# A change to a kernel

A Trainium2 kernel in Tile. Each change is traced through the code before it is run; then its result is given, and at the end why.

## The inputs

From the reference program:

~~~python
D_MODEL = 1024
BATCH = 1
SEQ = 4096
DEPTH = 1
HEAD_DIM = 64
SB_HEADS = 8
SW_HEADS = 8
SW_KV_HEADS = 2
SB_WIDTH = SB_HEADS * HEAD_DIM
SW_WIDTH = SW_HEADS * HEAD_DIM
SW_KV_WIDTH = SW_KV_HEADS * HEAD_DIM
MIX_WIDTH = SB_WIDTH + SW_WIDTH
WINDOW = 128
BLOCK = 128
RMS_EPS = 1e-6
NEG_INF = -1e30
IN_SPLIT_SIZES = (SB_WIDTH, SB_WIDTH, SB_WIDTH, SB_WIDTH, SW_WIDTH, SW_KV_WIDTH, SW_KV_WIDTH, SW_WIDTH)
IN_WIDTH = 4 * SB_WIDTH + 2 * SW_WIDTH + 2 * SW_KV_WIDTH
kernel_name = "hymba_stickbreak_swa_sink_adaln"
_drawn_inputs = setup_inputs
def setup_inputs(seed: int = 0) -> dict:
    key = jax.random.key(seed)
    ks = jax.random.split(key, 11)
    D = D_MODEL
    x = jax.random.normal(ks[0], (BATCH, SEQ, D), jnp.float32)
    c = jax.random.normal(ks[1], (BATCH, D), jnp.float32)
    w_ada = jax.random.normal(ks[2], (DEPTH, D, 3 * D), jnp.float32) * (0.5 * D ** -0.5)
    b_ada = jax.random.normal(ks[3], (DEPTH, 3 * D), jnp.float32) * 0.01
    norm_g = 1.0 + 0.01 * jax.random.normal(ks[4], (DEPTH, D), jnp.float32)
    w_in = jax.random.normal(ks[5], (DEPTH, D, IN_WIDTH), jnp.float32) * (D ** -0.5)
    sinks = jax.random.normal(ks[6], (DEPTH, SW_HEADS), jnp.float32) * 0.5
    w_out = jax.random.normal(ks[7], (DEPTH, MIX_WIDTH, D), jnp.float32) * (MIX_WIDTH ** -0.5)
    final_g = 1.0 + 0.01 * jax.random.normal(ks[8], (D,), jnp.float32)
    return {"x": x, "c": c, "w_ada": w_ada, "b_ada": b_ada, "norm_g": norm_g,
            "w_in": w_in, "sinks": sinks, "w_out": w_out, "final_g": final_g}
def setup_inputs(seed=0):
    import zlib
    import numpy as np
    out = dict(_drawn_inputs(seed))
    spreads = {}
    factors = {'b_ada': 8.0, 'norm_g': 8.0, 'sinks': 200.0, 'final_g': 200.0}
    for name, (base, spread) in spreads.items():
        noise = np.random.default_rng([zlib.crc32(name.encode()), seed]).standard_normal(out[name].shape)
        drawn = base * np.exp(spread * noise) if base else spread * noise
        out[name] = __import__('jax').numpy.asarray(drawn.astype(out[name].dtype))
    for name, factor in factors.items():
        out[name] = (out[name] * factor).astype(out[name].dtype)
    return out
~~~

## The kernel

This version passes the check below. Parts that the changes do not touch are left out, as marked.

~~~python
from contextlib import ExitStack
import concourse.bass as bass
import concourse.tile as tile
from concourse import mybir
from concourse._compat import with_exitstack
F32 = mybir.dt.float32
F16 = mybir.dt.float16
BF16 = mybir.dt.bfloat16
I32 = mybir.dt.int32
U8 = mybir.dt.uint8
AF = mybir.ActivationFunctionType
ALU = mybir.AluOpType
PSUM = bass.MemoryType.PSUM
DRAM = bass.MemoryType.DRAM
D = 1024
KD = D // 128
NCH = 26
VCH = (8, 9, 10, 11, 21)
SBQ, SBK, SBV, SBG, SWQ, SWK, SWV, SWG = 0, 4, 8, 12, 16, 20, 21, 22
T = 512
NB = T // 128
EPS = 1e-6
HS = 16.0
WS = 1024.0
PROJ = 1.0 / (HS * WS)
YS = 1.0 / 16.0
OUTS = 1.0 / (YS * WS)
NEG = -1e30
OORD = (4, 5, 6, 7, 0, 1, 2, 3)
TICK = 5200.0
LAG, LAG2, TAIL = 8000.0, 3000.0, 2500.0
PASSES = ((0, 0), (0, 1), (1, 0))
REACH = 64
class Ring:
    def __init__(self, pool, n):
        self.pool, self.n, self.at = pool, n, {}
    def tile(self, shape, dtype, tag=None, name=None):
        if tag is None:
            return self.pool.tile(shape, dtype, name=name)
        i = self.at.get(tag, 0)
        self.at[tag] = i + 1
        return self.pool.tile(shape, dtype, tag=f"{tag}{i % self.n}", name=name)
class Kern:
    def __init__(self, tc, x, c, w_ada, b_ada, norm_g, w_in, sinks, w_out, final_g, out):
        self.tc, self.nc = tc, tc.nc
        self.x, self.c, self.w_ada, self.b_ada, self.norm_g = x[0], c, w_ada[0], b_ada, norm_g
        self.w_in, self.sinks, self.w_out, self.final_g, self.out = w_in[0], sinks, w_out[0], final_g, out[0]
        self.S = self.x.shape[0]
        self.NS = self.S // T
        self.general = False
    def open_const(self, ctx):
        tc, nc = self.tc, self.nc
        p = ctx.enter_context(tc.tile_pool(name="const", bufs=1))
        self.const = p
        d = ctx.enter_context(tc.tile_pool(name="dram", bufs=1, space=DRAM))
        self.wsc = {i: d.tile([128, KD, 2, 128], F16, name=f"wsc{i}") for i in range(NCH) if i not in VCH}
        self.ident = p.tile([128, 128], F32, name="ident")
        self.wo = p.tile([128, KD, 2, D], F16, name="wo")
        self.wv = p.tile([128, KD, 2, 640], F16, name="wv")
        self.bias = p.tile([128, 256], BF16, name="bias")
        self.d1 = p.tile([128, 4, 128 + REACH], U8, name="d1")
        self.ones = p.tile([128, 1], F32, name="ones")
        self.arow = d.tile([1, D], F32, name="arow")
        self.srow = d.tile([1, D], F32, name="srow")
        self.a16 = p.tile([128, KD], F32, name="a16")
        self.s16 = p.tile([128, KD], F32, name="s16")
        self.sink = p.tile([128, 8], F32, name="sink")
        self.nsink = p.tile([128, 8], F32, name="nsink")
        self.mh = p.tile([128, 1], F32, name="mh")
        self.alive = p.tile([128, 4], F32, name="alive")
    def open_work(self, ctx, sfx, bufs):
        self.P = {}
        for nm, n in bufs.items():
            kw = dict(space=PSUM) if nm in ("mm", "z", "pv") else {}
            self.P[nm] = Ring(ctx.enter_context(self.tc.tile_pool(name=nm + sfx, bufs=1, **kw)), n)
    def f32t(self):
        return self.P["f"].tile([128, D], F32, tag="f", name="f")
    def mm(self):
        return self.P["mm"].tile([128, 512], F32, tag="mm", name="mm")
    def setup_small(self):
        nc = self.nc
        P = self.P
        rows = P["f"].tile([40, 128], F32, tag="f", name="rows")
# ... lines 84 to 94 left out
        col = self.const.tile([128, 40], F32, name="col")
        nc.vector.tensor_copy(col, ps[:, 0:40])
        cond = self.const.tile([128, KD], F32, name="cond")
        nc.scalar.activation(cond, col[:, 0:8], AF.Sigmoid)
        nc.vector.tensor_tensor(out=cond, in0=cond, in1=col[:, 0:8], op=ALU.mult)
        self.col, self.cond = col, cond
    def mod_part(self, which, k, st):
        nc = self.nc
        acc = self.acc0
        ck = self.cond[:, k:k + 1]
        if k == 0:
            nc.vector.tensor_scalar(out=acc, in0=st, scalar1=ck, scalar2=None, op0=ALU.mult)
        else:
            nc.vector.scalar_tensor_tensor(out=acc, in0=st, scalar=ck, in1=acc, op0=ALU.mult, op1=ALU.add)
    def mod_load(self, which, k, st):
        self.nc.sync.dma_start(out=st, in_=self.w_ada[k * 128:(k + 1) * 128, which * D:(which + 1) * D])
    def bc(self, name):
        return self.P["bc"].tile([128, D], F32, tag="bc", name=name)
    def mod_cols(self, which):
        nc = self.nc
        ps = self.P["pv"].tile([128, 512], F32, tag="pv", name="modps")
        for j in range(KD):
            nc.tensor.matmul(out=ps[:, j:j + 1], lhsT=self.acc0[:, j * 128:(j + 1) * 128], rhs=self.ones[:, 0:1],
                             start=True, stop=True)
        mod = self.const.tile([128, KD], F32, name=f"mod{which}")
        o = 16 + which * KD
        nc.vector.tensor_tensor(out=mod, in0=ps[:, 0:KD], in1=self.col[:, o:o + KD], op=ALU.add)
        return mod
    def setup_x0(self):
        nc = self.nc
        stage = self.wo.rearrange("p m e n -> p m (e n)").bitcast(F32)
# ... lines 126 to 129 left out
        xT = self.P["hT"].tile([128, KD, T], F32, tag="hT", name="xT")
        hT = self.new_hT(0)
# ... lines 132 to 134 left out
        for k in range(KD):
            self.mod_part(1, k, stage[:, k])
            self.mod_load(0, k, stage[:, k])
        for b in range(2, NB):
            self.x_norm(xs[b], hT[:, b, 0])
        self.run_later(9)
        scale = self.mod_cols(1)
        nc.vector.tensor_scalar(out=self.a16, in0=scale, scalar1=1.0, scalar2=HS, op0=ALU.add, op1=ALU.mult)
        nc.vector.tensor_tensor(out=self.a16, in0=self.a16, in1=self.col[:, 8:16], op=ALU.mult)
        for k in range(KD):
            ps = self.mm()
            for b in range(NB):
                nc.tensor.transpose(ps[:, b * 128:(b + 1) * 128], xs[b][:, k * 128:(k + 1) * 128], self.ident)
            nc.scalar.activation(xT[:, k, :], ps, AF.Identity, scale=self.a16[:, k:k + 1])
        self.stage_load()
        self.stage_load()
        self.stage_load()
        for k in range(KD):
            self.mod_part(0, k, stage[:, k])
        shift = self.mod_cols(0)
        self.stage_split()
        nc.vector.tensor_scalar(out=self.s16, in0=shift, scalar1=HS, scalar2=None, op0=ALU.mult)
        self.spare = xT
        for k in range(KD):
            xk = xT[:, k, :].rearrange("p (b t) -> p b t", t=128)
            nc.scalar.activation(hT[:, :, 0, k, :], xk, AF.Identity, bias=self.s16[:, k:k + 1])
            nc.vector.scalar_tensor_tensor(out=hT[:, :, 1, k, :], in0=xk, scalar=self.s16[:, k:k + 1],
                                           in1=hT[:, :, 0, k, :], op0=ALU.add, op1=ALU.subtract)
        for row, col in ((self.arow, self.a16), (self.srow, self.s16)):
            nc.sync.dma_start(out=row.rearrange("o (k p) -> p (o k)", p=128), in_=col)
    def new_hT(self, s):
        self.hT[s] = self.P["hT"].tile([128, NB, 2, KD, 128], F16, tag="hT", name="hT")
        return self.hT[s]
    def setup_masks(self):
        nc = self.nc
        nc.sync.dma_start(out=self.sink, in_=self.sinks.to_broadcast([128, 8]))
        nc.vector.tensor_scalar(out=self.nsink, in0=self.sink, scalar1=-1.0, scalar2=None, op0=ALU.mult)
        rel = self.P["nb"].tile([128, 256], F32, tag="nb", name="rel")
        nc.gpsimd.iota(rel, pattern=[[-1, 256]], base=128, channel_multiplier=1,
                       allow_small_or_imprecise_dtypes=True)
        nc.vector.tensor_scalar(out=self.bias, in0=rel, scalar1=-1.0, scalar2=None, op0=ALU.mult)
        nc.gpsimd.affine_select(out=self.bias, in_=self.bias, pattern=[[-1, 256]], compare_op=ALU.is_ge,
                                fill=NEG, base=128, channel_multiplier=1)
        nc.gpsimd.affine_select(out=self.bias, in_=self.bias, pattern=[[1, 256]], compare_op=ALU.is_ge,
                                fill=NEG, base=-1, channel_multiplier=-1)
        self.stick_ends(self.d1, REACH)
    def stick_ends(self, out, reach):
        nc = self.nc
        d1 = self.P["beta"].tile([128, 4, 128 + reach], F32, tag="beta", name="d1f")
        nc.gpsimd.memset(d1, 1.0)
        nc.gpsimd.affine_select(out=d1, in_=d1, pattern=[[0, 4], [1, 128 + reach]], compare_op=ALU.is_ge,
                                fill=0.0, base=-reach, channel_multiplier=-1)
        nc.vector.tensor_copy(out, d1)
    def setup_wo_items(self):
        nc = self.nc
        st, seen = {}, set()
        def load(i):
            if i >= 2 * KD or i in seen:
                return
            seen.add(i)
            t = st[i] = self.spare.rearrange("p (a b) t -> p a (b t)", b=2)[:, i % 4, :]
            if i < KD:
                self.mod_load(2, i, t)
            else:
                nc.sync.dma_start(out=t, in_=self.w_out[(i - KD) * 128:(i - KD + 1) * 128, :])
        def gates(i):
            self.mod_part(2, i, st.pop(i))
        def bcast():
            gb = st["gb"] = self.acc0
            for k in range(KD):
                sl = gb[:, k * 128:(k + 1) * 128]
                nc.vector.scalar_tensor_tensor(out=sl, in0=self.ident, scalar=self.col[:, 32 + k:33 + k], in1=sl,
                                               op0=ALU.mult, op1=ALU.add)
            ones = self.f32t()[:, 0:128]
            nc.vector.memset(ones, 1.0)
            self.later(5, lambda: spread(ones))
        def spread(ones):
            gb = st["gb"]
            pss = [self.mm(), self.mm()]
            for n in range(2):
                nc.tensor.matmul(out=pss[n], lhsT=ones, rhs=gb[:, n * 512:(n + 1) * 512], start=True, stop=True)
            for n in range(2):
                nc.vector.tensor_scalar(out=gb[:, n * 512:(n + 1) * 512], in0=pss[n], scalar1=WS, scalar2=None,
                                        op0=ALU.mult)
        def wo(i):
            t = st.pop(i)
            m = i - KD
            nc.vector.tensor_tensor(out=t, in0=t, in1=st["gb"], op=ALU.mult)
            self.later(2, lambda: halves(t, m))
        def halves(t, m):
            nc.scalar.activation(self.wo[:, m, 0, :], t, AF.Copy)
            nc.gpsimd.tensor_tensor(out=self.wo[:, m, 1, :], in0=t, in1=self.wo[:, m, 0, :], op=ALU.subtract)
        def first():
            for i in range(3):
                load(i)
        def step(i):
            load(i + 3 if i < KD else i + 2)
            gates(i) if i < KD else wo(i)
        out = [(0.0, first)] + [(0.0, lambda i=i: step(i)) for i in range(KD)] + [(0.0, bcast)]
        out += [(0.0, lambda: None)] * 3 + [(0.0, lambda i=i: step(i)) for i in range(KD, 2 * KD)]
        return out
    def stage_load(self):
        if self.spos[0] < len(self.sorder):
            c = self.sorder[self.spos[0]]
            self.spos[0] += 1
            st = self.f32t().rearrange("p (k n) -> p k n", n=128)
            self.nc.sync.dma_start(out=st, in_=self.w_in[:, c * 128:(c + 1) * 128].rearrange("(k p) n -> p k n", p=128))
            self.staged.append(st)
    def stage_split(self):
        nc = self.nc
        if self.spos[1] >= self.spos[0]:
            return
        c = self.sorder[self.spos[1]]
        self.spos[1] += 1
        st = self.staged.pop(0)
        if SBV <= c < SBV + 4:
            dst = self.wv[:, :, :, (c - SBV) * 128:(c - SBV + 1) * 128]
        elif c == SWV:
            dst = self.wv[:, :, :, 512:640]
        else:
            dst = self.wq[(0, c)] = self.P["w"].tile([128, KD, 2, 128], F16, tag="w", name="w")
        nc.scalar.activation(dst[:, :, 0, :], st, AF.Copy, scale=WS)
        nc.vector.scalar_tensor_tensor(out=dst[:, :, 1, :], in0=st, scalar=WS, in1=dst[:, :, 0, :],
                                       op0=ALU.mult, op1=ALU.subtract)
        if c not in VCH:
            self.later(4, lambda: nc.sync.dma_start(out=self.wsc[c][:], in_=dst))
    def w_prefetch(self, s, c):
        t = self.wq[(s, c)] = self.P["w"].tile([128, KD, 2, 128], F16, tag="w", name="w")
        self.nc.scalar.dma_start(out=t, in_=self.wsc[c][:])
    def load_fg(self):
        self.fg = self.bc("fg")
        self.nc.sync.dma_start(out=self.fg, in_=self.final_g.unsqueeze(0).to_broadcast([128, D]))
    def load_mod(self):
        self.ab, self.sb = self.bc("ab"), self.bc("sb")
        self.nc.sync.dma_start(out=self.ab, in_=self.arow.to_broadcast([128, D]))
        self.nc.sync.dma_start(out=self.sb, in_=self.srow.to_broadcast([128, D]))
    def rinv(self, ssq):
        nc = self.nc
        r = self.P["sm"].tile([128, 1], F32, tag="r", name="r")
        nc.gpsimd.tensor_scalar(out=r, in0=ssq, scalar1=1.0 / D, scalar2=EPS, op0=ALU.mult, op1=ALU.add)
        nc.gpsimd.tensor_tensor(out=r, in0=r, in1=self.mh, op=ALU.pow)
        return r
    def x_load(self, src):
        xt = self.f32t()
        self.nc.sync.dma_start(out=xt, in_=src)
        return xt
    def ssq(self, xt, junk):
        junk = junk.rearrange("p k t -> p (k t)").bitcast(BF16)
        ssq = self.P["sm"].tile([128, 1], F32, tag="ssq", name="ssq")
        self.nc.scalar.activation(junk, xt, AF.Square, accum_out=ssq)
        return self.rinv(ssq)
    def x_norm(self, xt, junk):
        r = self.ssq(xt, junk)
        self.later(2, lambda: self.nc.vector.tensor_scalar(out=xt, in0=xt, scalar1=r, scalar2=None, op0=ALU.mult))
    def later(self, n, fn):
        if self.general:
            fn()
        else:
            self.deferred.append([n, fn])
    def run_later(self, n=1):
        todo = self.deferred
        self.deferred = []
        for d in todo:
            d[0] -= n
            if d[0] <= 0:
                d[1]()
            else:
                self.deferred.append(d)
    def x_items(self, s, row0):
        nc = self.nc
        st = {}
        def load(b):
            if b == 0:
                self.load_mod()
            st[b] = self.x_load(self.x[bass.ds(row0 + b * 128, 128), :])
        def norm(b):
            xt = st[b]
            r = self.ssq(xt, self.hT[s][:, b, 0])
            self.later(2, lambda: modulate(xt, r))
        def modulate(xt, r):
            nc.vector.scalar_tensor_tensor(out=xt, in0=xt, scalar=r, in1=self.ab, op0=ALU.mult, op1=ALU.mult)
            nc.gpsimd.tensor_tensor(out=xt, in0=xt, in1=self.sb, op=ALU.add)
        def split(b):
            xt = st.pop(b)
            hl = self.P["hl"].tile([128, 2, D], F16, tag="hl", name="hl")
            nc.scalar.activation(hl[:, 0], xt, AF.Copy)
            nc.gpsimd.tensor_tensor(out=hl[:, 1], in0=xt, in1=hl[:, 0], op=ALU.subtract)
            self.later(5, lambda: transpose(b, hl))
        def transpose(b, hl):
            for e in range(2):
                nc.sync.dma_start_transpose(out=self.hT[s][:, b, e], in_=hl[:, e, :])
        return [[(0.0, lambda f=f, b=b: f(b)) for f in (load, norm, split)] for b in range(NB)]
    def chunk_items(self, s, c, evac):
        nc = self.nc
        st = {}
        items = []
        def part(k0):
            if k0 == 0:
                st["ps"] = self.mm()
                self.advance_w(s)
            elif k0 == 4 and s == 0 and self.spos[1] < 13:
                self.advance_w(s)
            w, hT, ps = self.wq[(s, c)], self.hT[s], st["ps"]
            for k in range(k0, k0 + 2):
                for i, (a, b) in enumerate(PASSES):
                    nc.tensor.matmul(out=ps, lhsT=w[:, k, a, :], rhs=hT[:, :, b, k, :],
                                     start=(k == 0 and i == 0), stop=(k == KD - 1 and i == 2))
            if k0 == KD - 2:
                evac(ps)
                del self.wq[(s, c)]
        for k0 in range(0, KD, 2):
            items.append((1300.0, lambda k0=k0: part(k0)))
        return items
    def split_heads(self, ps, dst, scale=(PROJ, PROJ)):
        nc = self.nc
        a, b = scale
        nc.scalar.activation(dst[0:64, 0], ps[0:64], AF.Copy, scale=a)
        nc.scalar.activation(dst[64:128, 1], ps[64:128], AF.Copy, scale=b)
        nc.vector.scalar_tensor_tensor(out=dst[64:128, 0], in0=ps[0:64], scalar=a, in1=dst[0:64, 0],
                                       op0=ALU.mult, op1=ALU.subtract)
        nc.vector.scalar_tensor_tensor(out=dst[0:64, 1], in0=ps[64:128], scalar=b, in1=dst[64:128, 1],
                                       op0=ALU.mult, op1=ALU.subtract)
    def evac_q(self, s, pair):
        def f(ps):
            nc = self.nc
            t = self.P["q"].tile([128, 2, 2, T], F16, tag="q", name="q")
            h = 2 * (pair - 4)
            self.split_heads(ps, t[:, 0], (PROJ, PROJ) if pair < 4 else (PROJ * 2.0 ** (h - 2), PROJ * 2.0 ** (h - 1)))
            self.later(1, lambda: turn(t))
            self.q[(s, pair)] = t
        def turn(t):
            for a, b in ((0, 64), (64, 0)):
                self.nc.scalar.dma_start(out=t[a:a + 64, 1], in_=t[b:b + 64, 0])
        return f
    def evac_k(self, s, pair, pool):
        def f(ps):
            t = self.P[pool].tile([128, 2, T], F16, tag=pool, name=pool)
            self.split_heads(ps, t)
            self.k[(s, pair)] = t
        return f
    def evac_g(self, s, pair):
        def f(ps):
            nc = self.nc
            t = self.P["gs"].tile([128, T], F32, tag="gs", name="gs")
            nc.scalar.activation(t, ps, AF.Sigmoid, scale=PROJ)
            nc.vector.scalar_tensor_tensor(out=t, in0=ps, scalar=PROJ * YS / WS, in1=t, op0=ALU.mult, op1=ALU.mult)
            self.g[(s, pair)] = t
        return f
    def v_items(self, s, blk0):
        nc = self.nc
        st = {}
        def evac(ps, tb, cols):
            if tb not in st:
                st[tb] = self.v[blk0 + tb] = self.P["v"].tile([128, 2, 640], F16, tag="v", name="v")
            else:
                self.vready.add(blk0 + tb)
            t = st[tb]
            nc.scalar.activation(t[:, 0, cols], ps, AF.Copy, scale=PROJ)
            nc.vector.scalar_tensor_tensor(out=t[:, 1, cols], in0=ps, scalar=PROJ, in1=t[:, 0, cols],
                                           op0=ALU.mult, op1=ALU.subtract)
        def part(tb, k0):
            if k0 == 0:
                st["ps"] = self.mm()
            hT, ps = self.hT[s], st["ps"]
            for k in range(k0, k0 + 2):
                for i, (b, a) in enumerate(PASSES):
                    nc.tensor.matmul(out=ps, lhsT=hT[:, tb, b, k, :], rhs=self.wv[:, k, a, 0:512],
                                     start=(k == 0 and i == 0), stop=(k == KD - 1 and i == 2))
            if k0 == KD - 2:
                evac(ps, tb, slice(0, 512))
        def shared(tb):
            hT = self.hT[s]
            if tb == 0:
                st["sw"] = self.mm()
            ps = st["sw"][:, tb * 128:(tb + 1) * 128]
            for k in range(KD):
                for i, (b, a) in enumerate(PASSES):
                    nc.tensor.matmul(out=ps, lhsT=hT[:, tb, b, k, :], rhs=self.wv[:, k, a, 512:640],
                                     start=(k == 0 and i == 0), stop=(k == KD - 1 and i == 2))
            if tb == NB - 1:
                for b in range(NB):
                    evac(st["sw"][:, b * 128:(b + 1) * 128], b, slice(512, 640))
        items = []
        for tb in range(NB):
            items.append([(1300.0, lambda tb=tb, k0=k0: part(tb, k0)) for k0 in range(0, KD, 2)])
        items.append([(1350.0, lambda tb=tb: shared(tb)) for tb in range(NB)])
        return items
    def att_s1(self, s, pair, g, st):
        nc = self.nc
        P = self.P
# ... lines 425 to 427 left out
        kp = self.kp[4 if sw else pair]
        z = P["z"].tile([128, 4, 256], F32, tag="z", name="z")
        k0 = 0 if sw or self.general else 128 - REACH
        W = 256 - k0
# ... lines 432 to 451 left out
        if not sw:
            nb = P["nb"].tile([128, 4, W], F32, tag="nb", name="nb")
            be = P["beta"].tile([128, 4, W], F32, tag="beta", name="beta")
# ... lines 455 to 471 left out
        else:
            sp = P["nb"].tile([128, 4, 256], F32, tag="nb", name="sp")
            p = P["beta"].tile([128, 4, 256], F32, tag="beta", name="p")
            nm = P["sm"].tile([128, 4], F32, tag="nm", name="nm")
            sm = P["sm"].tile([128, 4], F32, tag="smm", name="smm")
            es = P["sm"].tile([128, 4], F32, tag="es", name="es")
# ... lines 478 to 503 left out
    def split_w(self, st):
        nc = self.nc
        w, k0 = st["w32"], st["k0"]
        t = st["w"] = self.P["w16"].tile([128, 2, D], F16, tag="w16", name="w16")
        t4 = t.rearrange("p e (u n) -> p e u n", n=256)
        hi, lo = t4[:, 0, :, k0:256], t4[:, 1, :, k0:256]
        if k0:
            nc.gpsimd.memset(t4[:, :, :, 0:k0], 0.0)
        nc.scalar.activation(hi, w, AF.Copy, scale=WS)
        nc.vector.scalar_tensor_tensor(out=lo, in0=w, scalar=WS, in1=hi, op0=ALU.mult, op1=ALU.subtract)
    def att_s2(self, st):
        wT = st["wT"] = self.P["wT"].tile([128, 2, KD, 128], F16, tag="wT", name="wT")
        for e in range(2):
            self.nc.sync.dma_start_transpose(out=wT[:, e], in_=st["w"][:, e, :])
    def att_s3(self, s, pair, g, st, blk0):
        nc = self.nc
        sw = pair >= 4
        wT = st["wT"].rearrange("p e (h c) n -> p e h (c n)", h=2)
        pv = self.P["pv"].tile([128, 256], F32, tag="pv", name="pv")
# ... lines 523 to 531 left out
        cols = slice(g * 256, (g + 1) * 256)
        if self.general and not sw:
            nc.vector.tensor_copy(self.acc[:, pair, cols], pv)
            return
        self.gate(s, pair, g, pv)
    def gate(self, s, pair, g, pv):
        nc = self.nc
        if g == 0:
            self.yT[(s, pair)] = self.P["yT"].tile([128, 2, T], F16, tag="yT", name="yT")
        y = self.yT[(s, pair)]
        cols = slice(g * 256, (g + 1) * 256)
        y32 = self.g[(s, pair)][:, cols]
        nc.vector.tensor_tensor(out=y32, in0=pv, in1=y32, op=ALU.mult)
        nc.vector.tensor_copy(y[:, 0, cols], y32)
        nc.gpsimd.tensor_tensor(out=y[:, 1, cols], in0=y32, in1=y[:, 0, cols], op=ALU.subtract)
    def o_items(self, s, tb, row0):
        nc = self.nc
        st = {}
        items = []
        rows = bass.ds(row0 + tb * 128, 128)
        def norm(xt):
            if self.general or s + 2 >= self.NS:
                junk = self.hT[s if self.general else self.NS][:, tb, 0]
            else:
                junk = self.f32t().bitcast(F16)[:, 0:D].rearrange("p (k t) -> p k t", t=128)
            r = self.ssq(xt, junk)
            self.later(2, lambda: store(xt, r))
        def store(xt, r):
            nc.vector.scalar_tensor_tensor(out=xt, in0=xt, scalar=r, in1=self.fg, op0=ALU.mult, op1=ALU.mult)
            nc.sync.dma_start(out=self.out[rows, :], in_=xt)
        def part(n, ms):
            if n == 0 and ms[0] == OORD[0]:
                st["x"] = self.f32t()
                nc.sync.dma_start(out=st["x"], in_=self.x[rows, :])
            if ms[0] == OORD[0]:
                st[n] = self.mm()
            ps = st[n]
            for m in ms:
                y = self.yT[(s, m)]
                for i, (a, b) in enumerate(PASSES):
                    nc.tensor.matmul(out=ps, lhsT=y[:, a, tb * 128:(tb + 1) * 128],
                                     rhs=self.wo[:, m, b, n * 512:(n + 1) * 512],
                                     start=(m == OORD[0] and i == 0), stop=(m == OORD[-1] and i == 2))
            if ms[-1] == OORD[-1]:
                xt = st["x"]
                sl = slice(n * 512, (n + 1) * 512)
                nc.vector.scalar_tensor_tensor(out=xt[:, sl], in0=ps, scalar=OUTS, in1=xt[:, sl],
                                               op0=ALU.mult, op1=ALU.add)
# ... lines 580 to 582 left out
        for n in range(2):
            groups = [OORD[0:2], OORD[2:4], OORD[4:6], OORD[6:7], OORD[7:8]]
            items.append([(650.0 * len(ms), lambda n=n, ms=ms: part(n, ms)) for ms in groups])
        return items
    def o_block(self, s, tb, row0):
        return [it for half in self.o_items(s, tb, row0) for it in half]
    def advance_w(self, s):
        if s == 0 and self.spos[1] < len(self.sorder):
            self.stage_load()
            self.stage_split()
        elif s != "G" and self.wpos < len(self.worder):
            self.w_prefetch(*self.worder[self.wpos])
            self.wpos += 1
    def main(self):
        nc = self.nc
        NS = self.NS
        self.hT, self.q, self.k, self.g, self.v, self.yT, self.wq = {}, {}, {}, {}, {}, {}, {}
        self.kp = [self.P["kp"].tile([128, 2, 128], F16, name=f"kp{i}") for i in range(5)]
        order = [SWK, SWG, SWG + 1, SWG + 2, SWQ, SWQ + 1, SWG + 3, SWQ + 2, SWQ + 3]
        for p in range(4):
            order += [SBK + p, SBQ + p, SBG + p]
        self.worder = [(s, c) for s in range(1, NS) for c in order]
        self.sorder = [SWK, SWG, SWG + 1, SWG + 2, SBV, SWQ, SBV + 1, SWQ + 1, SBV + 2, SWG + 3, SBV + 3, SWV] + order[7:]
        self.spos, self.staged = [0, 0], []
        self.wpos = 0
        self.vready, self.deferred = {-1}, []
        self.acc0 = self.bc("acc0")
        self.setup_small()
        self.setup_masks()
        for i in range(5):
            nc.gpsimd.memset(self.kp[i], 0.0)
        v0 = self.P["v"].tile([128, 2, 640], F16, tag="v", name="v")
        nc.gpsimd.memset(v0, 0.0)
        self.v[-1] = v0
        self.setup_x0()
        self.stage_load()
        self.stage_split()
        fill = []
        ticks = []
        self.groups = []
        extra = self.setup_wo_items()
        beat = [0]
        def add(items, after=-1):
            for ns, f in items:
                fill.append((ns, f, after))
                beat[0] += 1
                if extra and beat[0] >= 4 and beat[0] % 5 in (0, 2):
                    fill.append((0.0, extra.pop(0)[1], -1))
        def pair_groups(s, pair):
            for g in range(2):
                self.groups.append((len(fill), s, pair, g))
        last_group = {}
        for s in range(NS):
            xi = self.x_items(s + 1, (s + 1) * T) if s + 1 < NS else []
            xat = {}
            when = ((2, 4, 6, 8), (3, 5, 7, 9), (4, 6, 8, 10)) if s else ((0, 2, 4, 6), (1, 3, 5, 7), (2, 4, 6, 8))
            for b, its in enumerate(xi):
                for i, it in enumerate(its):
                    xat.setdefault(when[i][b], []).append(it)
            unit = [0]
            def step(items, after=-1):
                add(items, after)
                if s:
                    add(xat.get(unit[0], []))
                unit[0] += 1
            if s:
                add([(0.0, lambda s=s: self.new_hT(s + 1))])
            step(self.chunk_items(s, SWK, self.evac_k(s, 4, "ksw")))
            for p in range(3):
                step(self.chunk_items(s, SWG + p, self.evac_g(s, 4 + p)))
            vi = self.v_items(s, s * NB)
            step(self.chunk_items(s, SWQ, self.evac_q(s, 4)))
            pair_groups(s, 4)
            nv = 5 if s else 3
            vo = [0, 1, 4, 2, 3]
            for i in vo[:nv]:
                step(vi[i])
            for p in range(1, 4):
                if p == 2:
                    add(self.chunk_items(s, SWG + 3, self.evac_g(s, 7)))
                step(self.chunk_items(s, SWQ + p, self.evac_q(s, 4 + p)))
                pair_groups(s, 4 + p)
                if s > 0 and p == 1:
                    add([(0.0, self.load_fg)])
                if s > 0:
                    add(self.o_block(s - 1, p - 1, (s - 1) * T), last_group[s - 1])
                elif p < 3:
                    add(vi[vo[2 + p]])
            if s > 0:
                add(self.o_block(s - 1, 3, (s - 1) * T), last_group[s - 1])
            for p in range(4):
                if s == 0 and p == 0:
                    assert not extra, len(extra)
                    add([(0.0, lambda: self.new_hT(1))])
                chunks = [self.chunk_items(s, SBK + p, self.evac_k(s, p, "ksb")),
                          self.chunk_items(s, SBQ + p, self.evac_q(s, p)),
                          self.chunk_items(s, SBG + p, self.evac_g(s, p))]
                for j, ch in enumerate(chunks):
                    for it in ch:
                        add([it])
                    if s == 0:
                        add(xat.get(3 * p + j, []))
                pair_groups(s, p)
            assert not extra
            last_group[s] = len(self.groups) - 1
        add([(0.0, self.load_fg)])
        for t0 in range(0, NB, 2):
            halves = [h for tb in (t0, t0 + 1) for h in self.o_items(NS - 1, tb, (NS - 1) * T)]
            for h in halves:
                add(h[:-1], len(self.groups) - 3)
            for h in halves:
                add(h[-1:], len(self.groups) - 2 + t0 // 2)
        G = self.groups
        state = [dict() for _ in G]
        nt = 2 * len(G) + 4
        done_s3 = [-1]
        def run_tick(t):
            g = t // 2
            if t % 2 == 0:
                if g < len(G):
                    _, s, p, gg = G[g]
                    self.att_s1(s, p, gg, state[g])
                return
            if g >= 2:
                _, s, p, gg = G[g - 2]
# ... lines 708 to 715 left out
        def ready(t, i):
            g = t // 2
            if t % 2 == 0:
                return g >= len(G) or G[g][0] <= i
            if g >= 2:
                _, s, p, gg = G[g - 2]
                return (s * NB + 2 * gg + 1) in self.vready
            return True
# ... lines 724 to 731 left out
        for i, (ns, f, after) in enumerate(fill):
# ... lines 733 to 746 left out
    def reach_flag(self):
        nc = self.nc
        m = self.P["sm"].tile([128, 1], F32, tag="ssq", name="am")
        nc.vector.tensor_reduce(out=m, in_=self.alive, op=ALU.max, axis=mybir.AxisListType.X)
        ps = self.P["pv"].tile([128, 512], F32, tag="pv", name="reach")
        nc.tensor.transpose(ps[0:1, 0:128], m, self.ident)
        nc.vector.tensor_reduce(out=m[0:1], in_=ps[0:1, 0:128], op=ALU.max, axis=mybir.AxisListType.X)
        self.flag = self.const.tile([1, 1], I32, name="flag")
        nc.vector.tensor_scalar(out=self.flag, in0=m[0:1], scalar1=0.0, scalar2=None, op0=ALU.is_gt)
    def older(self, qb, idx):
        nc = self.nc
        P = self.P
        kt = P["kv"].tile([128, 8, 128], F16, tag="ko", name="ko")
        vt = P["kv"].tile([128, 2, 512], F16, tag="vo", name="vo")
        nc.sync.dma_start(out=kt, in_=self.kd[bass.ds(idx, 1)].rearrange("o p h n -> (o p) h n"))
        nc.sync.dma_start(out=vt, in_=self.vd[bass.ds(idx, 1)].rearrange("o p j n -> (o p) j n"))
        z = P["z"].tile([128, 8, 128], F32, tag="z", name="zo")
        for h in range(8):
            for j in range(2):
                nc.tensor.matmul(out=z[:, h, :], lhsT=self.q[("G", h // 2)][:, j, h % 2, qb * 128:(qb + 1) * 128],
                                 rhs=kt[:, h, :], start=(j == 0), stop=(j == 1))
        st = {"w": P["w16"].tile([128, 2, D], F16, tag="w16", name="w16o")}
        for e in range(2):
            nb = P["nb"].tile([128, 4, 129], F32, tag="nb", name="nbo")
            be = P["beta"].tile([128, 4, 128], F32, tag="beta", name="beo")
            d1 = P["d1"].tile([128, 4, 129], F32, tag="d1", name="d1o")
# ... lines 773 to 784 left out
            w, t = be.rearrange("p u n -> p (u n)"), st["w"][:, :, 512 * e:512 * e + 512]
            nc.scalar.activation(t[:, 0], w, AF.Copy, scale=WS)
            nc.vector.scalar_tensor_tensor(out=t[:, 1], in0=w, scalar=WS, in1=t[:, 0], op0=ALU.mult, op1=ALU.subtract)
        self.att_s2(st)
        wT = st["wT"]
        pv = P["pv"].tile([128, 4, 128], F32, tag="pv", name="pvo")
        for p in range(4):
            for i, (a, b) in enumerate(PASSES):
                for h in range(2):
                    c = (2 * p + h) * 64
                    nc.tensor.matmul(out=pv[h * 64:(h + 1) * 64, p, :], lhsT=vt[:, a, c:c + 64],
                                     rhs=wT[:, b, 2 * p + h, :], start=(i == 0), stop=(i == 2), skip_group_check=True)
        acc = self.acc[:, :, qb * 128:(qb + 1) * 128]
        nc.vector.tensor_tensor(out=acc, in0=pv, in1=acc, op=ALU.add)
    def run_general(self, ctx):
        tc, nc = self.tc, self.nc
        NS = self.NS
        self.general = True
        self.open_work(ctx, "g", dict(f=3, hT=1, w=2, q=4, ksb=1, ksw=1, kp=1, v=4, nb=1, beta=1, w16=1, wT=1, gs=5,
                                      hl=1, bc=2, yT=8, sm=4, d1=1, kv=1, gp=1, mm=4, z=1, pv=2))
        dp = ctx.enter_context(tc.tile_pool(name="dramg", bufs=1, space=DRAM))
        nblk = NS * NB + 3
        self.kd = dp.tile([nblk, 128, 8, 128], F16, name="kd")
        self.vd = dp.tile([nblk, 128, 2, 512], F16, name="vd")
        gp = self.P["gp"]
        self.acc = gp.tile([128, 4, T], F32, name="acc")
        self.carry = gp.tile([128, NB, 8], F32, name="carry")
        self.bias0 = gp.tile([128, 256], BF16, name="bias0")
        self.d1 = gp.tile([128, 4, 256], U8, name="d1g")
        self.stick_ends(self.d1, 128)
        vprev = gp.tile([128, 2, 640], F16, name="vprev")
        self.kp = [self.P["kp"].tile([128, 2, 128], F16, name=f"kpg{i}") for i in range(5)]
        for t in self.kp + [vprev]:
            nc.vector.memset(t, 0.0)
        nc.vector.tensor_copy(self.bias0, self.bias)
        nc.vector.memset(self.bias0[:, 0:128], NEG)
        zero = self.P["f"].tile([128, 1024], F16, tag="f", name="zero")
# ... lines 822 to 825 left out
        def run(items):
            for _, f in items:
                f()
        with tc.For_i(0, NS, 1) as s:
            self.hT, self.q, self.k, self.g, self.v, self.yT, self.wq = {}, {}, {}, {}, {}, {}, {}
            row0 = s * T
            def chunk(c, evac):
                self.w_prefetch("G", c)
                run(self.chunk_items("G", c, evac))
            def attend(pair):
                for g in range(2):
                    st = {}
                    self.att_s1("G", pair, g, st)
                    self.split_w(st)
                    self.att_s2(st)
                    self.att_s3("G", pair, g, st, 0)
# ... lines 842 to 855 left out
            for p in range(4):
                chunk(SBK + p, self.evac_k("G", p, "ksb"))
                kt = self.k[("G", p)]
                for tb in range(NB):
                    nc.sync.dma_start(
                        out=self.kd[bass.ds(s * NB + (tb + 3), 1), :, 2 * p:2 * p + 2, :].rearrange(
                            "o p h n -> (o p) h n"),
                        in_=kt[:, :, tb * 128:(tb + 1) * 128])
                chunk(SBQ + p, self.evac_q("G", p))
                chunk(SBG + p, self.evac_g("G", p))
                attend(p)
            with tc.For_i(0, s * NB + 2, 1) as jj:
                for qb in range(NB):
                    idx = nc.s_assert_within(s * NB - jj + (qb + 1), 0, NS * NB + 2,
                                             skip_runtime_bounds_check_because="jj is at most s * NB + 1")
                    self.older(qb, idx)
            for p in range(4):
                for g in range(2):
                    self.gate("G", p, g, self.acc[:, p, g * 256:(g + 1) * 256])
            self.load_fg()
            for tb in range(NB):
                run(self.o_block("G", tb, row0))
            nc.vector.tensor_copy(vprev, self.v[NB - 1])
            nc.vector.tensor_copy(self.bias0, self.bias)
BUFS = dict(f=4, hT=2, w=3, q=2, ksb=2, ksw=1, kp=1, v=5, nb=1, beta=1, w16=1, wT=2, gs=4, hl=1, bc=2, yT=12, sm=2,
            mm=4, z=1, pv=2)
def finish(tc, kn):
    reach = tc.nc.values_load(kn.flag[0:1, 0:1], min_val=0, max_val=1)
    with tc.If(reach > 0):
        with ExitStack() as gctx:
            kn.run_general(gctx)
@with_exitstack
def body(ctx, tc, x, c, w_ada, b_ada, norm_g, w_in, sinks, w_out, final_g, out):
    kn = Kern(tc, x, c, w_ada, b_ada, norm_g, w_in, sinks, w_out, final_g, out)
    kn.open_const(ctx)
    with ExitStack() as wctx:
        kn.open_work(wctx, "", BUFS)
        with tc.manual_schedule():
            kn.main()
    finish(tc, kn)
_INS = ["x", "c", "w_ada", "b_ada", "norm_g", "w_in", "sinks", "w_out", "final_g"]
def kernel(**inputs):
    import numpy as _np
    import concourse.bacc as _bacc
    from concourse.bass_utils import run_bass_kernel_spmd as _run
    nc = _bacc.Bacc("TRN2", target_bir_lowering=False, num_devices=1)
    arrays, args = {}, []
    for name in _INS:
        a = _np.ascontiguousarray(inputs[name])
        arrays[f"in_{name}_dram"] = a
        args.append(nc.dram_tensor(f"in_{name}_dram", a.shape, mybir.dt.from_np(a.dtype), kind="ExternalInput").ap())
    args.append(nc.dram_tensor("out_0_dram", tuple(inputs["x"].shape), F32, kind="ExternalOutput").ap())
    with tile.TileContext(nc) as tc:
        body(tc, *args)
    r = _run(nc, [arrays], core_ids=[0])
    return r.results[0]["out_0_dram"]
~~~

## The check

Each version is built for the chip and then run in the instruction-level simulator with its race detector on. The run must end, and the outputs must be finite and agree with the reference within bounds. A version can fail by a data race, a semaphore race, a deadlock, NaN or inf, wrong values, a read of memory that it has not written, or a refusal by the build. The simulator fills memory that was never written with NaN and refuses most reads of bytes that still belong to an earlier tile. Tile gives a tile its slot at its first write; tiles of one tag take their slots in the order in which the code first writes them, while other ready work may be reordered; a deadlock over slots is found when the kernel is built.

## Change 1, to the kernel above

~~~diff
--- before.py
+++ after.py
@@ -151,10 +151,10 @@
         self.stage_load()
         for k in range(KD):
             self.mod_part(0, k, stage[:, k])
+            self.mod_load(2, k, stage[:, k])
         shift = self.mod_cols(0)
         self.stage_split()
         nc.vector.tensor_scalar(out=self.s16, in0=shift, scalar1=HS, scalar2=None, op0=ALU.mult)
-        self.spare = xT
         for k in range(KD):
             xk = xT[:, k, :].rearrange("p (b t) -> p b t", t=128)
             nc.scalar.activation(hT[:, :, 0, k, :], xk, AF.Identity, bias=self.s16[:, k:k + 1])
@@ -187,52 +187,44 @@
         nc.vector.tensor_copy(out, d1)
     def setup_wo_items(self):
         nc = self.nc
-        st, seen = {}, set()
-        def load(i):
-            if i >= 2 * KD or i in seen:
-                return
-            seen.add(i)
-            t = st[i] = self.spare.rearrange("p (a b) t -> p a (b t)", b=2)[:, i % 4, :]
-            if i < KD:
-                self.mod_load(2, i, t)
-            else:
-                nc.sync.dma_start(out=t, in_=self.w_out[(i - KD) * 128:(i - KD + 1) * 128, :])
-        def gates(i):
-            self.mod_part(2, i, st.pop(i))
+        pool = self.P["yT"].pool
+        half = lambda i, name: pool.tile([128, 512], F32, tag=f"yT{i}", name=name)
+        gb = [half(8 + n, "gb") for n in range(2)]
+        raw = self.wo.rearrange("p m e n -> p m (e n)").bitcast(F32)
+        st = {}
+        def gates(k):
+            ck = self.cond[:, k:k + 1]
+            for n in range(2):
+                t = raw[:, k, n * 512:(n + 1) * 512]
+                if k == 0:
+                    nc.vector.tensor_scalar(out=gb[n], in0=t, scalar1=ck, scalar2=None, op0=ALU.mult)
+                else:
+                    nc.vector.scalar_tensor_tensor(out=gb[n], in0=t, scalar=ck, in1=gb[n], op0=ALU.mult, op1=ALU.add)
+            self.later(4, lambda: nc.sync.dma_start(out=raw[:, k], in_=self.w_out[k * 128:(k + 1) * 128, :]))
         def bcast():
-            gb = st["gb"] = self.acc0
             for k in range(KD):
-                sl = gb[:, k * 128:(k + 1) * 128]
+                sl = gb[k // 4][:, (k % 4) * 128:(k % 4 + 1) * 128]
                 nc.vector.scalar_tensor_tensor(out=sl, in0=self.ident, scalar=self.col[:, 32 + k:33 + k], in1=sl,
                                                op0=ALU.mult, op1=ALU.add)
-            ones = self.f32t()[:, 0:128]
+            ones = st["ones"] = half(10, "onesq")[:, 0:128]
             nc.vector.memset(ones, 1.0)
-            self.later(5, lambda: spread(ones))
-        def spread(ones):
-            gb = st["gb"]
+        def spread():
             pss = [self.mm(), self.mm()]
             for n in range(2):
-                nc.tensor.matmul(out=pss[n], lhsT=ones, rhs=gb[:, n * 512:(n + 1) * 512], start=True, stop=True)
+                nc.tensor.matmul(out=pss[n], lhsT=st["ones"], rhs=gb[n], start=True, stop=True)
             for n in range(2):
-                nc.vector.tensor_scalar(out=gb[:, n * 512:(n + 1) * 512], in0=pss[n], scalar1=WS, scalar2=None,
-                                        op0=ALU.mult)
-        def wo(i):
-            t = st.pop(i)
-            m = i - KD
-            nc.vector.tensor_tensor(out=t, in0=t, in1=st["gb"], op=ALU.mult)
+                nc.vector.tensor_scalar(out=gb[n], in0=pss[n], scalar1=WS, scalar2=None, op0=ALU.mult)
+        def wo(m):
+            t = [half(10 + n, "wot") for n in range(2)]
+            for n in range(2):
+                nc.vector.tensor_tensor(out=t[n], in0=raw[:, m, n * 512:(n + 1) * 512], in1=gb[n], op=ALU.mult)
             self.later(2, lambda: halves(t, m))
         def halves(t, m):
-            nc.scalar.activation(self.wo[:, m, 0, :], t, AF.Copy)
-            nc.gpsimd.tensor_tensor(out=self.wo[:, m, 1, :], in0=t, in1=self.wo[:, m, 0, :], op=ALU.subtract)
-        def first():
-            for i in range(3):
-                load(i)
-        def step(i):
-            load(i + 3 if i < KD else i + 2)
-            gates(i) if i < KD else wo(i)
-        out = [(0.0, first)] + [(0.0, lambda i=i: step(i)) for i in range(KD)] + [(0.0, bcast)]
-        out += [(0.0, lambda: None)] * 3 + [(0.0, lambda i=i: step(i)) for i in range(KD, 2 * KD)]
-        return out
+            for n in range(2):
+                sl = slice(n * 512, (n + 1) * 512)
+                nc.scalar.activation(self.wo[:, m, 0, sl], t[n], AF.Copy)
+                nc.gpsimd.tensor_tensor(out=self.wo[:, m, 1, sl], in0=t[n], in1=self.wo[:, m, 0, sl], op=ALU.subtract)
+        return [lambda k=k: gates(k) for k in range(KD)] + [bcast, spread] + [lambda m=m: wo(m) for m in range(KD)]
     def stage_load(self):
         if self.spos[0] < len(self.sorder):
             c = self.sorder[self.spos[0]]
@@ -315,15 +307,18 @@
             nc.vector.scalar_tensor_tensor(out=xt, in0=xt, scalar=r, in1=self.ab, op0=ALU.mult, op1=ALU.mult)
             nc.gpsimd.tensor_tensor(out=xt, in0=xt, in1=self.sb, op=ALU.add)
         def split(b):
-            xt = st.pop(b)
-            hl = self.P["hl"].tile([128, 2, D], F16, tag="hl", name="hl")
-            nc.scalar.activation(hl[:, 0], xt, AF.Copy)
-            nc.gpsimd.tensor_tensor(out=hl[:, 1], in0=xt, in1=hl[:, 0], op=ALU.subtract)
-            self.later(5, lambda: transpose(b, hl))
-        def transpose(b, hl):
+            xt = st[b]
+            hi = self.P["hi"].tile([128, D], F16, tag="hi", name="hi")
+            lo = xt.bitcast(F16)[:, 0:D]
+            nc.scalar.activation(hi, xt, AF.Copy)
+            nc.gpsimd.tensor_tensor(out=lo, in0=xt, in1=hi, op=ALU.subtract)
+            st[b] = (hi, lo)
+        def turn(b):
+            hl = st.pop(b)
+            self.turned.add((s, b) if s != "G" else None)
             for e in range(2):
-                nc.sync.dma_start_transpose(out=self.hT[s][:, b, e], in_=hl[:, e, :])
-        return [[(0.0, lambda f=f, b=b: f(b)) for f in (load, norm, split)] for b in range(NB)]
+                nc.sync.dma_start_transpose(out=self.hT[s][:, b, e], in_=hl[e])
+        return [[(0.0, lambda f=f, b=b: f(b)) for f in (load, norm, split, turn)] for b in range(NB)]
     def chunk_items(self, s, c, evac):
         nc = self.nc
         st = {}
@@ -550,11 +545,9 @@
         items = []
         rows = bass.ds(row0 + tb * 128, 128)
         def norm(xt):
-            if self.general or s + 2 >= self.NS:
-                junk = self.hT[s if self.general else self.NS][:, tb, 0]
-            else:
-                junk = self.f32t().bitcast(F16)[:, 0:D].rearrange("p (k t) -> p k t", t=128)
-            r = self.ssq(xt, junk)
+            at = s if self.general else min(s + 2, self.NS)
+            assert (at, NB - 1) not in self.turned
+            r = self.ssq(xt, self.hT[at][:, NB - 1, 0])
             self.later(2, lambda: store(xt, r))
         def store(xt, r):
             nc.vector.scalar_tensor_tensor(out=xt, in0=xt, scalar=r, in1=self.fg, op0=ALU.mult, op1=ALU.mult)
@@ -603,7 +596,7 @@
             order += [SBK + p, SBQ + p, SBG + p]
         self.worder = [(s, c) for s in range(1, NS) for c in order]
         self.sorder = [SWK, SWG, SWG + 1, SWG + 2, SBV, SWQ, SBV + 1, SWQ + 1, SBV + 2, SWG + 3, SBV + 3, SWV] + order[7:]
-        self.spos, self.staged = [0, 0], []
+        self.spos, self.staged, self.turned = [0, 0], [], set()
         self.wpos = 0
         self.vready, self.deferred = {-1}, []
         self.acc0 = self.bc("acc0")
@@ -626,8 +619,8 @@
             for ns, f in items:
                 fill.append((ns, f, after))
                 beat[0] += 1
-                if extra and beat[0] >= 4 and beat[0] % 5 in (0, 2):
-                    fill.append((0.0, extra.pop(0)[1], -1))
+                if extra and beat[0] >= 20 and beat[0] % 4 == 0:
+                    fill.append((0.0, extra.pop(0), -1))
         def pair_groups(s, pair):
             for g in range(2):
                 self.groups.append((len(fill), s, pair, g))
@@ -635,18 +628,17 @@
         for s in range(NS):
             xi = self.x_items(s + 1, (s + 1) * T) if s + 1 < NS else []
             xat = {}
-            when = ((2, 4, 6, 8), (3, 5, 7, 9), (4, 6, 8, 10)) if s else ((0, 2, 4, 6), (1, 3, 5, 7), (2, 4, 6, 8))
+            o = 1 if s else 8
+            when = [[o + i + 3 * b for b in range(NB)] for i in (0, 1, 2, 5)]
             for b, its in enumerate(xi):
                 for i, it in enumerate(its):
                     xat.setdefault(when[i][b], []).append(it)
             unit = [0]
             def step(items, after=-1):
                 add(items, after)
-                if s:
-                    add(xat.get(unit[0], []))
+                add(xat.pop(unit[0], []))
                 unit[0] += 1
-            if s:
-                add([(0.0, lambda s=s: self.new_hT(s + 1))])
+            add([(0.0, lambda s=s: self.new_hT(s + 1))])
             step(self.chunk_items(s, SWK, self.evac_k(s, 4, "ksw")))
             for p in range(3):
                 step(self.chunk_items(s, SWG + p, self.evac_g(s, 4 + p)))
@@ -659,7 +651,7 @@
                 step(vi[i])
             for p in range(1, 4):
                 if p == 2:
-                    add(self.chunk_items(s, SWG + 3, self.evac_g(s, 7)))
+                    step(self.chunk_items(s, SWG + 3, self.evac_g(s, 7)))
                 step(self.chunk_items(s, SWQ + p, self.evac_q(s, 4 + p)))
                 pair_groups(s, 4 + p)
                 if s > 0 and p == 1:
@@ -667,23 +659,17 @@
                 if s > 0:
                     add(self.o_block(s - 1, p - 1, (s - 1) * T), last_group[s - 1])
                 elif p < 3:
-                    add(vi[vo[2 + p]])
+                    step(vi[vo[2 + p]])
             if s > 0:
                 add(self.o_block(s - 1, 3, (s - 1) * T), last_group[s - 1])
             for p in range(4):
-                if s == 0 and p == 0:
-                    assert not extra, len(extra)
-                    add([(0.0, lambda: self.new_hT(1))])
                 chunks = [self.chunk_items(s, SBK + p, self.evac_k(s, p, "ksb")),
                           self.chunk_items(s, SBQ + p, self.evac_q(s, p)),
                           self.chunk_items(s, SBG + p, self.evac_g(s, p))]
-                for j, ch in enumerate(chunks):
-                    for it in ch:
-                        add([it])
-                    if s == 0:
-                        add(xat.get(3 * p + j, []))
+                for ch in chunks:
+                    step(ch)
                 pair_groups(s, p)
-            assert not extra
+            assert not extra and not xat, (len(extra), xat)
             last_group[s] = len(self.groups) - 1
         add([(0.0, self.load_fg)])
         for t0 in range(0, NB, 2):
@@ -801,7 +787,7 @@
         NS = self.NS
         self.general = True
         self.open_work(ctx, "g", dict(f=3, hT=1, w=2, q=4, ksb=1, ksw=1, kp=1, v=4, nb=1, beta=1, w16=1, wT=1, gs=5,
-                                      hl=1, bc=2, yT=8, sm=4, d1=1, kv=1, gp=1, mm=4, z=1, pv=2))
+                                      hi=2, bc=2, yT=8, sm=4, d1=1, kv=1, gp=1, mm=4, z=1, pv=2))
         dp = ctx.enter_context(tc.tile_pool(name="dramg", bufs=1, space=DRAM))
         nblk = NS * NB + 3
         self.kd = dp.tile([nblk, 128, 8, 128], F16, name="kd")
@@ -877,7 +863,7 @@
                 run(self.o_block("G", tb, row0))
             nc.vector.tensor_copy(vprev, self.v[NB - 1])
             nc.vector.tensor_copy(self.bias0, self.bias)
-BUFS = dict(f=4, hT=2, w=3, q=2, ksb=2, ksw=1, kp=1, v=5, nb=1, beta=1, w16=1, wT=2, gs=4, hl=1, bc=2, yT=12, sm=2,
+BUFS = dict(f=4, hT=2, w=3, q=2, ksb=2, ksw=1, kp=1, v=5, nb=1, beta=1, w16=1, wT=2, gs=4, hi=2, bc=2, yT=12, sm=2,
             mm=4, z=1, pv=2)
 def finish(tc, kn):
     reach = tc.nc.values_load(kn.flag[0:1, 0:1], min_val=0, max_val=1)
@@ -892,6 +878,7 @@
         kn.open_work(wctx, "", BUFS)
         with tc.manual_schedule():
             kn.main()
+        print("FREE", __import__("concourse.tile").tile.free_sbuf_bytes_per_partition(tc))
     finish(tc, kn)
 _INS = ["x", "c", "w_ada", "b_ada", "norm_g", "w_in", "sinks", "w_out", "final_g"]
 def kernel(**inputs):
~~~

### Trace

1. The diff, hunk by hunk.
   - `setup_x0`: `mod_load(2, k, stage[:, k])` follows each `mod_part(0, ...)`; `self.spare` goes.
   - `setup_wo_items`: accumulators and temporaries are `[128,512]` F32 tiles under tags `yT8`..`yT11`; the raw data sits in `self.wo`'s bytes.
   - `x_items`: `hl` becomes `hi` (2 slots), `lo` lies inside `xt`, and a fourth item `turn` issues the transposes.
   - `o_items.norm`: the junk is block 3 of a later `hT`, with an assert on `self.turned`.
   - `main`: new beats for `extra`, a new `when`, `new_hT(s + 1)` at the head of every s, and `step` where `add` stood.
   - General path and `BUFS`: `hi=2` for `hl=1`. `body`: a print.

2. `raw` in `self.wo`. One m of `wo` is 2 * 1024 F16 = 4096 B, which is 1024 F32. `gates(k)` reads `raw[:, k]`, then 4 items later the w_out DMA overwrites it. These are accesses of one tile in program order, so Tile orders them. `wo(m)` reads `raw[:, m]` into `t`, and `halves` then writes `wo[:, m]`. Every first read has a writer: `mod_load(2, ...)` for the gates, the later DMA for `wo(m)`. This closes.

3. yT tags. `[128,512]` F32 is 2048 B, the same as `[128,2,512]` F16. Ring indices 0..7 serve s = 0, so `yT8` is next wanted at s = 1. The 18 extras start at beat 20, one per 4 beats, so the last is popped at beat 88. Units 0..25 of s = 0 give 26 * 4 = 104 beats before x items, so they all finish. `wo(m+1)` comes about 5 fill entries after `wo(m)`, while `halves` is due after 2 calls of `run_later`; the loop that calls it is left out. Nothing printed contradicts the order.

4. Operands. The gpsimd subtraction writes `lo = xt.bitcast(F16)[:, 0:D]` while reading `xt` F32. Element j is written at byte 2j and read at byte 4j, so each write lies at or behind its read in an ascending stream. Whether GpSimd's chunked reads and writes keep that, the Trainium skill does not say. The transposes read `hi` and `lo`, both SBUF F16.

5. `hT`. `new_hT(1)` takes `hT0`, held by `xT`, whose last reads are in `setup_x0`. `new_hT(2)` takes the slot of `hT[0]` after the s = 0 uses. The assert in `norm`: at s = 1 the o_blocks end before unit 14, and turn(3) is at 1 + 5 + 9 = 15. At the tail, `at` is NS, which nothing turns, and `hT[NS]` exists through `new_hT(s + 1)` at s = NS-1. This closes.

6. The f ring: `xt` now lives until `turn`, because `lo` is inside it. Is its slot asked for earlier? `Ring` has 4 tags `f0`..`f3` in a pool with `bufs=1`, so the fourth `f32t()` after a given one wants the same bytes. For s = 0, o = 8: load(b) at 8, 11, 14, 17; split(0) at 10; turn(0) at 13, added after unit 13's own items.

7. Units of s = 0. SWK 0, SWG 1..3, SWQ 4, v items 5..7. p=1: SWQ+1 is 8, v is 9. p=2: SWG+3 is 10, SWQ+2 is 11, v is 12. p=3: SWQ+3 is 13. Each chunk unit calls `advance_w(0)` at k0 = 0, and again at k0 = 4 while `spos[1] < 13`. From the printed loads and splits `spos` is [4, 2] before unit 0, [14, 12] after unit 4 and [15, 13] after unit 8; the second call has then ended. `sorder` has 12 + 14 = 26 entries, so loading continues.

8. Calls of `f32t`, with x0 at ring index n at the end of unit 8: unit 10 stage_load n+1, unit 11 stage_load n+2, x1 at the end of unit 11 n+3, unit 13 stage_load at k0 = 0 n+4. Index n+4 has x0's tag. The DMA `self.nc.sync.dma_start(out=st, ...)` is that tile's first write and comes before unit 13's trailing `turn(0)`, which still reads `lo` of x0. Further `f32t` calls in omitted code would only bring the reuse forward.

9. Can the order resolve itself? The release of x0 depends on all its accessors, `turn(0)` included. `turn(0)` is `nc.sync.dma_start_transpose`, issued on the same sync queue after the stage DMA, under `tc.manual_schedule()`. The stage DMA waits for the slot and the transpose stands behind it. Before the change the last reader of `xt` was `split`, two units after its load in that phase, and `hl` carried the data on. The cycle is closed: a slot deadlock.

10. The bc ring, 2 tags. `ab` and `sb` hold both. At s = 1 norm(3) is at unit 1 + 1 + 9 = 11, and its `modulate` reads `self.ab` and queues a read of `self.sb`. `load_fg` is added after SWQ+1, unit 10, and takes one of the two slots whatever the parity. Its DMA on sync would wait for a modulate still to come; on VectorE that modulate stands behind o_block evacuations that need x loads queued behind the fg DMA. The old `when` put norm(3) at unit 9, before `load_fg`. This is a second, independent cycle.

11. Space. The changed pools: `hl` was one tile of 4096 B, `hi` is two of 2048 B, so there is no growth. The print calls `free_sbuf_bytes_per_partition`; whether that name exists is not shown.

12. Weighing. The f-ring cycle in s = 0 (steps 6 to 9) is met first and rests on printed counts; the bc cycle in s = 1 follows. Both leave a wait for a slot whose last reader is placed later in the same in-order streams, so the race and value classes are not reached. The overlap in `lo` and the print are smaller risks. The forecast is a deadlock over slots, found when the kernel is built.

Verdict before the run: it deadlocks (chance of passing: 4 in 100).

### Result

The version deadlocked.

~~~text
DeadlockException: Deadlock detected!
Tile f_1172 (needed by I-1173, InstDMACopy from kernel.py::233) is waiting for a slot of tag 'f0' of pool 'f' (bufs=1); all of that tag's slots are held by f_871.
Tile w16_1302 (needed by I-1303, InstActivation from kernel.py::507) is waiting for a slot of tag 'w160' of pool 'w16' (bufs=1); all of that tag's slots are held by w16_1163.
If the tiles on a line above must be live at the same time, raise bufs= for their tag or give some of them another tag.
  line 895, in kernel: with tile.TileContext(nc) as tc:
~~~

## Trying a fix

Steps 6 to 9 found it: `f_1172`, written by the stage DMA of line 233, wants `f0`, held by `f_871`, whose `turn` stands behind that DMA on sync; `w16_1302` likely waits behind the same queue. Turns must precede reuse in both phases, without meeting step 10's cycle.

~~~diff
--- before.py
+++ after.py
@@ -546,7 +546,12 @@
         rows = bass.ds(row0 + tb * 128, 128)
         def norm(xt):
-            at = s if self.general else min(s + 2, self.NS)
-            assert (at, NB - 1) not in self.turned
-            r = self.ssq(xt, self.hT[at][:, NB - 1, 0])
+            if self.general or s + 2 >= self.NS:
+                at = s if self.general else self.NS
+                assert (at, NB - 1) not in self.turned
+                junk = self.hT[at][:, NB - 1, 0]
+            else:
+                hi = self.P["hi"].tile([128, D], F16, tag="hi", name="hi")
+                junk = hi.rearrange("p (k t) -> p k t", t=128)
+            r = self.ssq(xt, junk)
             self.later(2, lambda: store(xt, r))
         def store(xt, r):
@@ -629,6 +634,6 @@
             xi = self.x_items(s + 1, (s + 1) * T) if s + 1 < NS else []
             xat = {}
-            o = 1 if s else 8
-            when = [[o + i + 3 * b for b in range(NB)] for i in (0, 1, 2, 5)]
+            o, gap = (2, 2) if s else (8, 3)
+            when = [[o + i + gap * b for b in range(NB)] for i in range(4)]
             for b, its in enumerate(xi):
                 for i, it in enumerate(its):
~~~

At s = 0 `turn(0)` ends unit 11, before n+4 in unit 13; later turns also precede reuse. At s = 1 `norm(3)` is at 9, before `load_fg`, and `turn(3)` at 11, before the fourth o_block wants its f slot. Block 3 is then live, so the junk moves to `hi`, whose third-last user turned at 9; no pool grows. The omitted loop, the in-place `lo` and the moved output junk remain risks, moderate against the closed counts. Chance of passing: 77 in 100.

The patched version passed the check.

The pass confirms the new schedule and junk together; neither hunk was run alone, nor the patched version on a chip. This cures the deadlock. It gives up the block 3 junk while `s + 2 < self.NS`, and two units between `split` and `turn`. The forecast's "third-last user" is wrong: the first junk reuses the slot of the second-last `hi` tile, whose turn is at 9.

## Why change 1 failed

The rule, from the check's description and the code: a slot frees only after its last reader, so that reader may not stand behind the slot's next writer, whether in one in-order queue or through a chain of waits. Earlier, `hl` carried the data and `split` was the last reader of `xt`, on ScalarE and GpSimd.

Two more cycles in s = 1, recounted but not run, would have followed. One is step 10's. In the other, x3 loads after unit 10 and the four `o_block` x loads follow, the fourth after unit 13. That one wants the tag of x3, whose `turn` was at 15, on the same sync queue. Turning x3 earlier ends this, but with `turn(3)` at 11 block 3 of that `hT` holds live data before the `norm` calls of the last three `o_block`s, so their junk needs other bytes.

On a chip. The build stops while the instructions are being ordered, so no program exists and nothing reaches a chip.

On a chip. The build stops while the instructions are being ordered, so no program exists and nothing reaches a chip.

The trace in hindsight. Steps 6 to 9 decided it: the count n+1 to n+4 holds, and the message names the `stage_load` DMA. Step 10's cycle in s = 1 also recounts; the run stopped without showing it. Step 5 checked `turn(3)` at 15 against the assert, but the f ring was not counted there, where the fourth `o_block` asks for that tile's slot first. Step 7 began from the printed loads only, and step 3's timing of `run_later` rested on left-out lines. The doubt about the print is settled: the error arose at the exit of `TileContext`, after it. Step 4's overlap in `lo` is still in the patched version, which passed in the simulator.

To carry over. When a change lets a later reader use a ring tile's bytes, count every allocation from that ring between the tile's load and its new last reader, in emission order and in every phase of the schedule. Here the reader has to be issued before the fourth following `f32t()` tile is written.
